# A change to a kernel

A Trainium2 kernel in Tile. Each change is traced through the code before it is run; then its result is given, and at the end why.

## The inputs

From the reference program:

~~~python
D_MODEL = 1024
BATCH = 1
SEQ = 256
DEPTH = 2
MEM_LEN = 256
LRU_WIDTH = D_MODEL // 2
LRU_BLOCKS = 8
LRU_BLOCK_DIM = LRU_WIDTH // LRU_BLOCKS
LRU_CONV = 4
LRU_C = 8.0
NSA_HEADS = 8
NSA_KV_HEADS = 2
HEAD_DIM = 64
CMP_LEN = 32
CMP_STRIDE = 16
CMP_HIDDEN = 128
SEL_BLOCK = 64
SEL_TOP = 16
WINDOW = 512
NSA_QBLOCK = 64
ROPE_THETA = 500000.0
ROT_DIM = HEAD_DIM // 4
SC_WIDTH = D_MODEL
SC_CONV = 3
XA_HEADS = 4
XA_HEAD_DIM = D_MODEL // XA_HEADS
N_GROUPS = 4
EXPERTS_PER_GROUP = 4
N_EXPERTS = N_GROUPS * EXPERTS_PER_GROUP
TOP_K = 2
D_EXPERT = D_MODEL // 2
EPS = 1e-6
NEG = -1e30
FORCE = 1e9
N_EVEN = (DEPTH + 1) // 2
N_ODD = DEPTH // 2
MIX_WIDTH = LRU_WIDTH + NSA_HEADS * HEAD_DIM
EVEN_SPLITS = (LRU_WIDTH, LRU_WIDTH, NSA_HEADS * HEAD_DIM) + (NSA_KV_HEADS * HEAD_DIM,) * 6 + (NSA_HEADS * 3,)
EVEN_PROJ = int(sum(EVEN_SPLITS))
EVEN_OFFSETS = tuple(int(o) for o in np.cumsum(EVEN_SPLITS)[:-1])
kernel_name = 'hybrid_rglru_nsa_shortconv_hmoe'
~~~

The reference program's inputs, by name, type and shape:

~~~text
x: float32 [1, 256, 1024]
mem: float32 [1, 256, 1024]
positions: int32 [1, 256]
norm_mix: float32 [2, 1024]
norm_xattn: float32 [2, 1024]
norm_mem: float32 [2, 1024]
norm_ffn: float32 [2, 1024]
norm_final: float32 [1024]
even_w_in: float32 [1, 1024, 2328]
even_w_out: float32 [1, 1024, 1024]
lru_conv_w: float32 [1, 4, 512]
lru_conv_b: float32 [1, 512]
lru_w_r: float32 [1, 8, 64, 64]
lru_b_r: float32 [1, 512]
lru_w_i: float32 [1, 8, 64, 64]
lru_b_i: float32 [1, 512]
lru_lambda: float32 [1, 512]
nsa_cmp_pos_k: float32 [1, 32, 64]
nsa_cmp_w1_k: float32 [1, 2048, 128]
nsa_cmp_w2_k: float32 [1, 128, 64]
nsa_cmp_pos_v: float32 [1, 32, 64]
nsa_cmp_w1_v: float32 [1, 2048, 128]
nsa_cmp_w2_v: float32 [1, 128, 64]
odd_w_in: float32 [1, 1024, 3072]
odd_conv_w: float32 [1, 3, 1024]
odd_w_out: float32 [1, 1024, 1024]
xa_wq: float32 [2, 1024, 1024]
xa_wk: float32 [2, 1024, 1024]
xa_wv: float32 [2, 1024, 1024]
xa_wo: float32 [2, 1024, 1024]
moe_w_group: float32 [2, 1024, 4]
moe_b_group: float32 [2, 4]
moe_w_expert: float32 [2, 1024, 16]
moe_b_expert: float32 [2, 16]
moe_w_gate: float32 [2, 16, 1024, 512]
moe_w_up: float32 [2, 16, 1024, 512]
moe_w_down: float32 [2, 16, 512, 1024]
~~~

## The kernel

This version passes the check below. Parts that the changes do not touch are left out, as marked.

~~~python
from contextlib import ExitStack, nullcontext
import numpy as np
import concourse.bass as bass
import concourse.tile as tile
from concourse import mybir
from concourse._compat import with_exitstack
F32 = mybir.dt.float32
F32R = mybir.dt.float32r
BF16 = mybir.dt.bfloat16
I32 = mybir.dt.int32
AF = mybir.ActivationFunctionType
ALU = mybir.AluOpType
AX = mybir.AxisListType
PSUM = bass.MemoryType.PSUM
D = 1024
T = 256
TT = 2
J = 8
NEG = -1e30
EPS = 1e-6
NE = 16
DE = 512
CAP = 64
NX = 7
C_GELU = 0.7978845608028654
A_GELU = 0.044715
def bits(v, n):
    m, e = np.frexp(v)
    return float(np.ldexp(np.floor(np.ldexp(m, n)), int(e) - n))
def pieces(v, n, count):
    out = []
    for _ in range(count - 1):
        p = bits(v, n)
        out.append(p)
        v -= p
    out.append(float(np.float32(v)))
    return out
TWO_PI = pieces(6.283185307179586476925286766559, 10, 5)
INV_FREQ = [float(v) for v in (500000.0 ** (-np.arange(8) / 8.0)).astype(np.float32)]
@with_exitstack
def hybrid_trunk_kernel(ctx: ExitStack, tc: tile.TileContext, x, mem, positions, norm_mix, norm_xattn,
# ... lines 42 to 47 left out
    V, S, P, G = nc.vector, nc.scalar, nc.tensor, nc.gpsimd
    const = ctx.enter_context(tc.tile_pool(name="const", bufs=1))
    act8 = ctx.enter_context(tc.tile_pool(name="act8", bufs=4))
    kvp = ctx.enter_context(tc.tile_pool(name="kvp", bufs=1))
    spl = ctx.enter_context(tc.tile_pool(name="spl", bufs=3))
    sm = ctx.enter_context(tc.tile_pool(name="sm", bufs=2))
    wpool = ctx.enter_context(tc.tile_pool(name="wpool", bufs=6))
    psum = {t: ctx.enter_context(tc.tile_pool(name="ps" + t, bufs=n, space=PSUM))
            for t, n in (("A", 3), ("B", 2), ("C", 2), ("O", 1))}
    mctx = ExitStack()
    mix = mctx.enter_context(tc.tile_pool(name="mix", bufs=1))
    def bank(tag, name="ps"):
        return psum[tag].tile([128, 512], F32, tag=tag, name=name + tag)
    def busy(w, src, n):
        ps = bank("O", "busy")
        for _ in range(n):
            P.matmul(ps[:, 0:src.free_size()], w, src, start=True, stop=True)
    def b8(name, dt=F32):
        return act8.tile([128, 2048], dt, tag="b8", name=name)
    def x8(shape, name, dt=F32):
        return extra.tile(shape, dt, tag="x", name=name)
    def first(n=4000):
        return tc.high_priority(offset=n)
    ones_b = const.tile([128, 128], BF16, name="ones_b")
    V.memset(ones_b, 1.0)
    busy(ones_b, ones_b[:, None, :].to_broadcast([128, 4, 128]), 16)
    h = const.tile([128, TT, D], F32, name="h")
    for tt in range(TT):
        nc.sync.dma_start(h[:, tt, :], x[0, tt * 128:(tt + 1) * 128, :])
    jp = mix.tile([128, 128], I32, name="jp")
    G.iota(jp, pattern=[[1, 128]], base=0, channel_multiplier=-1)
    ident = const.tile([128, 128], F32, name="ident")
    V.tensor_scalar(ident, jp, 0.0, None, op0=ALU.is_equal)
    ident_b = mix.tile([128, 128], BF16, name="ident_b")
    V.tensor_copy(ident_b, ident)
    caus_b = mix.tile([128, 128], BF16, name="caus_b")
    V.tensor_scalar(caus_b, jp, 0.0, NEG, op0=ALU.is_gt, op1=ALU.mult)
    upper_b = const.tile([128, 128], BF16, name="upper_b")
    V.tensor_scalar(upper_b, jp, 0.0, None, op0=ALU.is_gt)
    iota64 = const.tile([128, CAP], F32, name="iota64")
    G.iota(iota64, pattern=[[1, CAP]], base=1, channel_multiplier=0, allow_small_or_imprecise_dtypes=True)
    earlier = const.tile([128, 4, 4], F32, name="earlier")
    G.iota(earlier, pattern=[[1, 4], [-1, 4]], base=0, channel_multiplier=0, allow_small_or_imprecise_dtypes=True)
    V.tensor_scalar(earlier, earlier, 0.0, None, op0=ALU.is_gt)
    cm_i = mix.tile([128, TT, 15], F32, name="cm_i")
    G.iota(cm_i, pattern=[[128, TT], [-16, 15]], base=-31, channel_multiplier=1,
           allow_small_or_imprecise_dtypes=True)
    cm01 = mix.tile([128, TT, 15], F32, name="cm01")
    V.tensor_scalar(cm01, cm_i, 0.0, None, op0=ALU.is_ge)
    cmneg = mix.tile([128, TT, 15], F32, name="cmneg")
    V.tensor_scalar(cmneg, cm_i, 0.0, NEG, op0=ALU.is_lt, op1=ALU.mult)
    two_id = const.tile([128, 20], F32, name="two_id")
    V.tensor_add(two_id, ident[:, 0:20], ident[:, 64:84])
    mhalf = const.tile([128, 2], F32, name="mhalf")
    V.memset(mhalf, -0.5)
    gains = {}
    def load_gain(nm, src, l):
        t = const.tile([128, J], F32, name=f"{nm}{l}")
        nc.sync.dma_start(t, src[l].rearrange("(p j) -> p j", j=J))
        gains[nm, l] = t
    rows = mix.tile([88, 128], F32, name="rows")
# ... lines 109 to 122 left out
    def load_router(l):
        t = const.tile([128, J, 20], F32, name=f"wr{l}")
        nc.sync.dma_start(t[:, :, 0:4], moe_w_group[l].rearrange("(p j) e -> p j e", j=J))
        nc.sync.dma_start(t[:, :, 4:20], moe_w_expert[l].rearrange("(p j) e -> p j e", j=J))
        wr.append(t)
        b = const.tile([128, 20], F32, name=f"rb{l}")
        nc.sync.dma_start(b[:, 0:4], moe_b_group[l:l + 1, :].broadcast_to([128, 4]))
        nc.sync.dma_start(b[:, 4:20], moe_b_expert[l:l + 1, :].broadcast_to([128, 16]))
        rb.append(b)
        G.tensor_mul(t, t, gains["ffn", l][:, :, None].to_broadcast([128, J, 20]))
    def square_sum(src, acc, eng):
        junk = (sm if eng == "S" else mix).tile([128, 512], BF16, name="junk" + eng, tag="junk" + eng, bufs=1)
        if eng == "S":
            S.activation(junk, src, AF.Square, accum_out=acc)
        else:
            V.scalar_tensor_tensor(junk, src, 1.0, src, op0=ALU.mult, op1=ALU.mult, accum_out=acc)
    def sumsq(src, engs="SV"):
        ss = sm.tile([128, 2, TT], F32, name="ss")
        for tt in range(TT):
            for half in range(2):
                square_sum(src[:, tt, half * 512:(half + 1) * 512], ss[:, half, tt:tt + 1], engs[half])
        return ss
    ss_of_h = []
    def h_add(tt, half, ps, ss=None):
        hs = h[:, tt, half * 512:(half + 1) * 512]
        V.tensor_add(hs, hs, ps)
        if ss is not None:
            square_sum(hs, ss[:, half, tt:tt + 1], "S")
    def new_ss():
        ss = sm.tile([128, 2, TT], F32, name="ss2")
        ss_of_h.append(ss)
        return ss
    def rstd_of(ss):
        ms = sm.tile([128, TT], F32, name="ms")
        V.tensor_add(ms, ss[:, 0, :], ss[:, 1, :])
        V.tensor_scalar(ms, ms, 1.0 / D, EPS, op0=ALU.mult, op1=ALU.add)
        rs = sm.tile([128, TT], F32, name="rs")
        G.tensor_tensor(rs, ms, mhalf, op=ALU.pow)
        return rs
    def norm_T(src, ss, g, name, xs, tags="BC"):
        rs = rstd_of(ss)
        V.tensor_scalar(xs[:, 0, :], src[:, 0, :], rs[:, 0:1], None, op0=ALU.mult)
# ... lines 165 to 179 left out
    def wtile(shape, name="w"):
        return wpool.tile(shape, F32, tag="w", name=name)
    def load_cols(w2d, c0, n, jlo, jn):
        t = wtile([128, jn, n])
        nc.sync.dma_start(t, w2d.rearrange("(p j) n -> p j n", j=J)[:, jlo:jlo + jn, c0:c0 + n])
        return t
    def load_blk(w2d, c0, n, klo, kn):
        t = wtile([128, kn, n])
        nc.sync.dma_start(t, w2d.rearrange("(k p) n -> p k n", p=128)[:, klo:klo + kn, c0:c0 + n])
        return t
    def split(t):
        a, n = t.shape[1], t.shape[2]
        hi = spl.tile([128, a, n], F32R, tag="hi", name="hi")
        lo = spl.tile([128, a, n], F32R, tag="lo", name="lo")
        S.copy(hi, t)
        V.tensor_sub(lo, t, hi.bitcast(F32))
        return hi, lo
    def unit_splits(t):
        n = t.shape[2]
        per = 1024 // n
        out = []
        for s0 in range(0, t.shape[1], per):
            hi, lo = split(t[:, s0:s0 + per, :])
            out += [(hi[:, jj], lo[:, jj]) for jj in range(per)]
        return out
    def proj_T(loads, xh, xl, ps):
        for load, k0 in loads:
            parts = unit_splits(load())
            for tt in range(TT):
                sl = slice(tt * 128, (tt + 1) * 128)
                for jj, (hi, lo) in enumerate(parts):
                    k = k0 + jj
                    P.matmul(ps[tt], xh[:, k, sl], hi, start=(k == 0), stop=False)
                    P.matmul(ps[tt], xh[:, k, sl], lo, start=False, stop=False)
                    P.matmul(ps[tt], xl[:, k, sl], hi, start=False, stop=(k == J - 1))
            yield
    def proj_F(loads, xh, xl, ps):
        for load, k0 in loads:
# ... lines 218 to 237 left out
            yield
    def col_loads(w2d, c0, n=512):
        if n == 256:
            return [(lambda: load_cols(w2d, c0, n, 0, 8), 0)]
        return [(lambda j0=j0: load_cols(w2d, c0, n, j0, 4), j0) for j0 in (0, 4)]
    def blk_loads(w2d, c0):
        return [(lambda k0=k0: load_blk(w2d, c0, 512, k0, 4), k0) for k0 in (0, 4)]
    def gen_F(w2d, c0, n, xh, xl, use):
        ps = [bank("A", "F").rearrange("p (f t) -> p f t", f=2) for _ in range(n // 256)]
        for last, _ in enumerate(proj_F(col_loads(w2d, c0, n), xh, xl, ps)):
            if last == (0 if n == 256 else 1):
                for i, b in enumerate(ps):
                    use(i, b)
            yield
    def gen_T(loads, xh, xl, use):
        ps = [bank("A", "T") for _ in range(TT)]
        for last, _ in enumerate(proj_T(loads, xh, xl, ps)):
            if last == 1:
                for tt in range(TT):
                    use(tt, ps[tt])
            yield
    def run(gen, n=10 ** 6):
        for _ in range(n):
            if next(gen, 0) == 0:
                return
    kv_tiles = {}
    def gen_kv(l):
        m = kvp.tile([128, 2048], F32, tag="VM", name=f"mem{l}").rearrange("p (t d) -> p t d", t=TT)
        for tt in range(TT):
# ... lines 267 to 269 left out
        KT = kvp.tile([128, J, T], F32, tag="KT", name="KT")
        for half in range(2):
            def use(i, b):
                S.copy(KT[:, half * 4 + 2 * i:half * 4 + 2 * i + 2, :], b)
            yield from gen_F(xa_wk[l], half * 512, 512, mh, ml, use)
        VM = kvp.tile([128, TT, D], F32, tag="VM", name="VM")
        kv_tiles[l] = KT, VM
        for half in range(2):
            def use(tt, b):
                S.copy(VM[:, tt, half * 512:(half + 1) * 512], b)
            yield from gen_T(col_loads(xa_wv[l], half * 512), mh, ml, use)
    def out_proj(loads_of, xh, xl):
        ss = new_ss()
        for half in range(2):
            def use(tt, b):
                h_add(tt, half, b, ss)
            run(gen_T(loads_of(half), xh, xl, use))
    def cross_attn(l, kv, n_before, n_mid):
# ... lines 288 to 292 left out
            def use(i, b):
                S.copy(qT[:, half * 4 + 2 * i:half * 4 + 2 * i + 2, :], b)
            run(gen_F(xa_wq[l], half * 512, 512, xh, xl, use))
        run(kv, n_mid)
        KT, VM = kv_tiles[l]
        Pt = x8([128, TT, 4, T], "Pt")
        PT = x8([128, 2, 4, T], "PT")
        scale = 1.0 / 16.0
        units = [(tt, hp) for tt in range(TT) for hp in range(2)]
        sco = {}
        def score(u):
            tt, hp = units[u]
            s = sco[u] = bank("B", "s").rearrange("p (h m) -> p h m", h=2)
            for hh in range(2):
                hd = 2 * hp + hh
                for k in range(2):
                    P.matmul(s[:, hh, :], qT[:, 2 * hd + k, tt * 128:(tt + 1) * 128], KT[:, 2 * hd + k, :],
                             start=(k == 0), stop=(k == 1))
        with first():
            score(0)
            score(1)
            for u, (tt, hp) in enumerate(units):
                s = sco.pop(u)
                mx = sm.tile([128, 2], F32, name="xmx")
                V.tensor_reduce(mx, s, axis=AX.X, op=ALU.max)
                nm = sm.tile([128, 2], F32, name="xnm")
                V.tensor_scalar(nm, mx, -scale, None, op0=ALU.mult)
                su = sm.tile([128, 2], F32, name="xsu")
# ... lines 321 to 323 left out
                rc = sm.tile([128, 2], F32, name="xrc")
# ... lines 325 to 347 left out
    def route(mp, l, hT, rs, between):
        lg_ps = bank("C", "lg")[:, 0:T]
        lgT = mp.tile([128, T], F32, name="lgT", tag="s2", bufs=3)
# ... lines 351 to 360 left out
        for tt in range(TT):
            P.matmul(lp[:, tt, :], lgT[:, tt * 128:(tt + 1) * 128], two_id, start=True, stop=True)
        busy(ident, lgT, 8)
        def small(name, *shape):
            return sm.tile([128] + list(shape), F32, name=name, bufs=1)
        NG = 5 * TT
        lo = small("lo", NG, 4)
        for tt in range(TT):
# ... lines 369 to 371 left out
        scratch = mp.tile([128, 512], F32, name="scratch", tag="s2", bufs=3)
        above, ties = (scratch[:, i * 160:(i + 1) * 160].rearrange("p (g e f) -> p g e f", e=4, f=4) for i in (0, 1))
        V.tensor_tensor(ties, a, b, op=ALU.is_equal)
        V.tensor_mul(ties, ties, earlier[:, None, :, :].to_broadcast([128, NG, 4, 4]))
        V.tensor_tensor(above, a, b, op=ALU.is_gt)
        V.tensor_add(above, above, ties)
        rank = small("rank", NG, 4)
        V.tensor_reduce(rank, above, axis=AX.X, op=ALU.add)
        one, s12 = small("one", NG, 4), small("s12", NG, 4)
        V.tensor_scalar(one, rank, 0.0, None, op0=ALU.is_equal)
        V.tensor_scalar(s12, rank, 1.0, None, op0=ALU.is_le)
        def experts(x):
            return x.rearrange("p (t g) e -> p t g e", t=TT)[:, :, 1:5, :]
        def group_of(x):
            return x.rearrange("p (t g) e -> p t g e", t=TT)[:, :, 0, :]
        shape = [128, TT, 4, 4]
        gsel = group_of(one)[:, :, :, None].to_broadcast(shape)
        selb = sm.tile([128, TT, NE], BF16, name="selb", bufs=1)
# ... lines 390 to 396 left out
        posm = small("posm", TT, NE)
        V.scalar_tensor_tensor(posm, cps[:, 0:2, :], 1.0, selb, op0=ALU.add, op1=ALU.mult)
        m1, m2 = small("m1", NG), small("m2", NG)
        V.tensor_reduce(m1, lo, axis=AX.X, op=ALU.max)
# ... lines 401 to 407 left out
        V.tensor_reduce(m2, second, axis=AX.X, op=ALU.add)
        gs = small("gs", TT)
        V.tensor_reduce(gs, gx, axis=AX.X, op=ALU.add)
# ... lines 411 to 414 left out
        V.tensor_scalar(wa, m2, 1.0, None, op0=ALU.add)
# ... lines 416 to 422 left out
        G.tensor_add(two, two, first_w)
        gate = small("gate", TT, NE)
        G.tensor_tensor(gate.rearrange("p t (g e) -> p t g e", g=4), experts(two), gsel, op=ALU.mult)
        cmax = small("cmax", 1)
        V.tensor_reduce(cmax, cps[:, 2, :], axis=AX.X, op=ALU.max)
        over = sm.tile([128, 1], I32, name="over", bufs=1)
        V.tensor_scalar(over, cmax, float(-CAP), None, op0=ALU.add)
        return gate, posm, over
    def dispatch(mp, l, xs, gate, posm, e0, n):
        Pm = mp.tile([128, TT, n, CAP], F32R, name="Pm", tag="s2", bufs=3)
        PG = mp.tile([128, TT, n, CAP], F32, name="PG", tag="s2", bufs=3)
        for tt in range(TT):
            V.tensor_tensor(Pm[:, tt], iota64[:, None, :].to_broadcast([128, n, CAP]),
                            posm[:, tt, e0:e0 + n, None].to_broadcast([128, n, CAP]), op=ALU.is_equal)
            G.tensor_tensor(PG[:, tt], Pm[:, tt].bitcast(F32),
                            gate[:, tt, e0:e0 + n, None].to_broadcast([128, n, CAP]), op=ALU.mult)
        N = n * CAP
        Xg = [mp.tile([128, J, 128], F32, name="XgT", tag="XgT", bufs=2) for _ in range(n // 2)]
        per = 512 // N
        def gather(lo, hi):
            for j0 in range(lo, hi, per):
                ps = bank("B", "g").rearrange("p (j s) -> p j s", j=per)
                for jj in range(per):
                    i = 0
                    for tt in range(TT):
                        for part in xs:
                            P.matmul(ps[:, jj, :], part[:, tt, :, j0 + jj],
                                     Pm[:, tt].rearrange("p e s -> p (e s)"), start=(i == 0), stop=(i == 3))
                            i += 1
                for jj in range(per):
                    j = j0 + jj
                    for pi in range(n // 2):
                        src, g = ps[:, jj, pi * 128:(pi + 1) * 128], gains["ffn", l][:, j:j + 1]
                        if j % 2:
                            S.activation(Xg[pi][:, j, :], src, AF.Copy, scale=g)
                        else:
                            V.tensor_scalar(Xg[pi][:, j, :], src, g, None, op0=ALU.mult)
        pairs = [[X] for X in Xg]
        def rest():
            gather(J // 2, J)
            for pi in range(n // 2):
                PT = mp.tile([128, T], F32R, name="PT", bufs=2)
                gsl = mp.tile([128, 1], F32, name="gsl", bufs=3)
                pj = sm.tile([128, T], BF16, name="pj", tag="junkS", bufs=1)
                ptp = bank("C", "pt")[:, 0:T]
                for tt in range(TT):
                    P.transpose(ptp[:, tt * 128:(tt + 1) * 128],
                                PG[:, tt, 2 * pi:2 * pi + 2, :].rearrange("p e s -> p (e s)"), ident)
                V.tensor_scalar(PT, ptp, 0.0, None, op0=ALU.is_gt)
                S.activation(pj, ptp, AF.Copy, accum_out=gsl)
                pairs[pi] += [PT, gsl]
        gather(0, J // 2)
        return pairs, rest
    DOWN = [(0, D, 0, 2), (0, D, 2, 2)]
    DOWN_LAST = [(0, 512, 0, 4), (512, 512, 0, 2), (512, 512, 2, 2)]
    DOWN_ROWS = [(c0, 512, j, 1) for c0 in (0, 512) for j in range(4)]
    def pair_chunks(l, e0, step, down):
        for w3 in (moe_w_gate[l], moe_w_up[l]):
            for j0 in range(0, J, step):
                for i in range(2):
                    yield [step, DE], w3[e0 + i].rearrange("(p j) f -> p j f", j=J)[:, j0:j0 + step, :]
        w3 = [moe_w_down[l][e0 + i].rearrange("(p j) n -> p j n", j=4) for i in range(2)]
        for c0, cn, j0, jn in down:
            for i in range(2):
                yield [jn, cn], w3[i][:, j0:j0 + jn, c0:c0 + cn]
    class Stream:
        def __init__(self, chunks, ring):
            self.chunks, self.ring, self.n, self.ready = chunks, ring, 0, []
            for _ in ring:
                self.load()
        def load(self):
            c = next(self.chunks, None)
            if c is None:
                return
# ... lines 497 to 501 left out
            for i, (pool, tag) in enumerate(slot):
                t = pool.tile([128, n, cols], F32, tag=tag, name="we")
# ... lines 504 to 506 left out
        def take(self, n):
            out, self.ready = self.ready[:n], self.ready[n:]
            return out
        def used(self, n):
            for _ in range(n):
                self.load()
    class Direct:
        def __init__(self, chunks, pool):
            self.chunks, self.pool = chunks, pool
        def take(self, n):
            t = self.pool.tile([128, n, 1, 512], F32, tag="XgT", name="wov", bufs=2)
            for i in range(n):
                nc.sync.dma_start(t[:, i], next(self.chunks)[1])
            return [[t[:, i, 0, :]] for i in range(n)]
        def used(self, n):
            pass
    def expert_pair(mp, stream, pair, step, cuts, ss=None, rest=None):
        XgT = pair[0]
        acc = {}
        for nm in "gu":
            acc[nm] = bank("A", "e" + nm)
            for j0 in range(0, J, step):
                with first() if rest else nullcontext():
                    ws = stream.take(2)
                    for jj in range(step):
                        j = j0 + jj
                        for i in range(2):
                            P.matmul(acc[nm][i * 64:(i + 1) * 64, :], XgT[:, j, i * 64:(i + 1) * 64], ws[i][jj],
                                     start=(j == 0), stop=(j == J - 1))
                    stream.used(2)
                    if rest:
                        rest()
                        rest = None
        PT, gsl = pair[1:]
        hs = mp.tile([128, DE], F32, name="hs", tag="s2", bufs=3)
        S.activation(hs, acc["g"], AF.Tanh, scale=0.5)
        V.scalar_tensor_tensor(hs, hs, 1.0, acc["g"], op0=ALU.add, op1=ALU.mult)
        V.scalar_tensor_tensor(hs, hs, 0.5, acc["u"], op0=ALU.mult, op1=ALU.mult)
        hp = bank("C", "h").rearrange("p (j s) -> p j s", j=4)
        h4 = hs.rearrange("p (f j) -> p f j", j=4)
        for j in range(4):
            P.transpose(hp[:, j, :], h4[:, :, j], ident)
        hT = mp.tile([128, 4, 128], F32, name="hT", tag="s2", bufs=3)
        S.copy(hT, hp)
        py = [bank("A", "ey"), bank("O", "ey")]
        def down(nh, j, i, w):
            P.matmul(py[nh][i * 64:(i + 1) * 64, :], hT[:, j, i * 64:(i + 1) * 64], w,
                     start=(j == 0), stop=(j == 3))
        def back(nh):
            yh = mp.tile([128, 512], F32R, name="yh", tag="s2", bufs=3)
            yl = mp.tile([128, 512], F32R, name="yl", tag="s2", bufs=3)
            S.activation(yh, py[nh], AF.Copy, scale=gsl)
            V.scalar_tensor_tensor(yl, py[nh], gsl, yh.bitcast(F32), op0=ALU.mult, op1=ALU.subtract)
            for tt in range(TT):
                po = bank("B", "po")
                ts_ = slice(tt * 128, (tt + 1) * 128)
                P.matmul(po, PT[:, ts_], yh, start=True, stop=False)
                P.matmul(po, PT[:, ts_], yl, start=False, stop=True)
                h_add(tt, nh, po, ss)
        for c0, cn, j0, jn in cuts:
            ws = stream.take(2)
            halves = range(c0 // 512, (c0 + cn) // 512)
            for jj in range(jn):
                for nh in halves:
                    for i in range(2):
                        down(nh, j0 + jj, i, ws[i][jj][:, nh * 512 - c0:nh * 512 - c0 + 512])
            stream.used(2)
            if j0 + jn == 4:
                for nh in halves:
                    back(nh)
    def moe(l, ring, fill=None, n_fill=0):
        with ExitStack() as mctx:
            mp = mctx.enter_context(tc.tile_pool(name=f"moe{l}", bufs=1, reuse_waits="tile"))
            if fill is not None:
                run(fill, n_fill)
            stream = Stream((c for e in range(0, NE, 2) for c in pair_chunks(l, e, 4, DOWN_LAST if e == NE - 2 else DOWN)), ring)
            with first():
                rs = rstd_of(ss_of_h[-1])
                hT = [mp.tile([128, J // 2, T], F32, name="hTr", tag="XgT", bufs=2) for _ in range(2)]
                s4 = h.rearrange("p t (a j) -> p t a j", j=J)
                for jp2 in range(J // 2):
                    ps = bank("BC"[jp2 % 2], "n").rearrange("p (j t) -> p j t", j=2)
                    for jj in range(2):
                        for tt in range(TT):
                            P.transpose(ps[:, jj, tt * 128:(tt + 1) * 128], s4[:, tt, :, 2 * jp2 + jj], ident)
                    (S.copy if jp2 % 2 else V.tensor_copy)(hT[jp2 // 2][:, jp2 % 2 * 2:jp2 % 2 * 2 + 2, :], ps)
                xsh = b8("xsh", F32R).rearrange("p (t d) -> p t d", t=TT)
                xsl = b8("xsl", F32R).rearrange("p (t d) -> p t d", t=TT)
                V.tensor_scalar(xsh[:, 0, :], h[:, 0, :], rs[:, 0:1], None, op0=ALU.mult)
                S.activation(xsh[:, 1, :], h[:, 1, :], AF.Copy, scale=rs[:, 1:2])
                def low_part():
                    V.scalar_tensor_tensor(xsl[:, 0, :], h[:, 0, :], rs[:, 0:1], xsh[:, 0, :].bitcast(F32),
                                           op0=ALU.mult, op1=ALU.subtract)
                    for c in (slice(0, 512), slice(512, D)):
                        t = mp.tile([128, 512], F32, name="xt", tag="s2", bufs=3)
                        S.activation(t, h[:, 1, c], AF.Copy, scale=rs[:, 1:2])
                        G.tensor_sub(xsl[:, 1, c], t, xsh[:, 1, c].bitcast(F32))
                xs = [t.rearrange("p t (a j) -> p t a j", j=J) for t in (xsh, xsl)]
                gate, posm, over = route(mp, l, hT, rs, low_part)
                posm2 = sm.tile([128, TT, NE], F32, name="posm2", bufs=1)
                G.tensor_copy(posm2, posm)
            for q in range(4):
                if q == 3:
                    n_over = nc.values_load(over[0:1, 0:1])
                    with tc.If(n_over > 0):
                        with tc.For_i(0, 3, 1):
                            V.tensor_scalar(posm2, posm2, float(-CAP), None, op0=ALU.add)
                            rest = Direct((c for e in range(0, NE, 2) for c in pair_chunks(l, e, 1, DOWN_ROWS)), mp)
                            for e in range(0, NE, 2):
                                pairs, last_part = dispatch(mp, l, xs, gate, posm2, e, 2)
                                last_part()
                                expert_pair(mp, rest, pairs[0], 1, DOWN_ROWS)
                with first(4000 if q == 0 else 1000):
                    pairs, last_part = dispatch(mp, l, xs, gate, posm, 4 * q, 4)
                    if q:
                        last_part()
                for pi, pair in enumerate(pairs):
                    last = q == 3 and pi == 1
                    expert_pair(mp, stream, pair, 4, DOWN_LAST if last else DOWN, new_ss() if last else None,
                                last_part if q == pi == 0 else None)
    def even_mixer(kv_fill):
        w = even_w_in[0]
        load_gain("mix", norm_mix, 0)
        xh, xl = norm_T(h, sumsq(h), gains["mix", 0], "x", kvp.tile([128, TT, D], F32, tag="KT", name="xs"))
        Xp = mix.tile([128, 2, 2, 128], F32, name="Xp")
        def use_kc(i, ps):
            for kv in range(2):
                for g in range(2):
                    for par in range(2):
                        (V.tensor_copy if par else S.copy)(Xp[par * 64:(par + 1) * 64, kv, g, :],
                                                           ps[g * 64:(g + 1) * 64, kv, par::2])
        run(gen_F(w, 1536, 256, xh, xl, use_kc))
        wgl = mix.tile([128, J, 24], F32, name="wgl")
        nc.sync.dma_start(wgl, w.rearrange("(p j) n -> p j n", j=J)[:, :, 2304:2328])
        load_rows()
        pos_i = mix.tile([128, TT], I32, name="pos_i")
        nc.sync.dma_start(pos_i, positions[0].rearrange("(t p) -> p t", p=128))
        w2 = {}
        for nm, src in (("k", nsa_cmp_w2_k), ("v", nsa_cmp_w2_v)):
            t = mix.tile([128, 64], F32, name=f"w2{nm}")
            nc.sync.dma_start(t, src[0])
            w2[nm] = t
        kv_tm = mix.tile([128, TT, 512], F32, name="kv_tm")
        run(gen_T(col_loads(w, 1792), xh, xl, lambda tt, b: S.copy(kv_tm[:, tt, :], b)))
        glh = mix.tile([128, J, 24], F32R, name="glh")
        gll = mix.tile([128, J, 24], F32R, name="gll")
# ... lines 653 to 659 left out
        glT = mix.tile([24, T], F32, name="glT")
# ... lines 661 to 671 left out
        pf = mix.tile([128, TT], F32, name="pf", bufs=1)
        V.tensor_copy(pf, pos_i)
        def t16(name):
            return mix.tile([128, TT, 8], F32, name=name, bufs=1)
# ... lines 676 to 680 left out
        def rint(o, i, sc):
            V.tensor_scalar(o, i, sc, magic, op0=ALU.mult, op1=ALU.add)
            V.tensor_scalar(o, o, -magic, None, op0=ALU.add)
# ... lines 684 to 686 left out
        def red(kk, f):
            V.scalar_tensor_tensor(r, kk, -f, r, op0=ALU.mult, op1=ALU.add)
# ... lines 689 to 703 left out
        V.tensor_tensor(kt, kt, r, op=ALU.max)
        V.tensor_scalar(kt, kt, -1.0, 1.5707963267948966, op0=ALU.mult, op1=ALU.add)
        S.activation(cs, kt, AF.Sin)
        q_tm = mix.tile([128, TT, 512], F32, name="q_tm", tag="qtm")
        def use_q(tt, b):
            S.copy(q_tm[:, tt, :].rearrange("p (hh g d) -> p g hh d", g=2, hh=4),
                   b.rearrange("p (g hh d) -> p g hh d", g=2, hh=4))
        run(gen_T(col_loads(w, 1024), xh, xl, use_q))
        kcT = mix.tile([128, 15], F32, name="kcT")
        vc = mix.tile([15, 2, 64], F32, name="vc")
        for kv in range(2):
            Xq = mix.tile([128, 16, 2, 15], F32, name="Xq", tag="Pu", bufs=2)
# ... lines 716 to 725 left out
            hcT = mix.tile([128, 30], F32, name="hcT")
            t1 = mix.tile([128, 30], F32, name="ht1")
# ... lines 728 to 745 left out
        qr = mix.tile([128, TT, 512], F32, name="qr", tag="qr")
        G.tensor_copy(qr.rearrange("p t (h d) -> p (t h) d", d=64)[:, :, 16:],
                      q_tm.rearrange("p t (h d) -> p (t h) d", d=64)[:, :, 16:])
        rt = [mix.tile([128, 8, 8], F32, name=f"rt{i}", bufs=1) for i in range(4)]
        def rope(srcs, dsts, tt, n):
            a, b = srcs
            shp = [128, n, 8]
            c_b = cs[:, tt, None, :].to_broadcast(shp)
            s_b = sn[:, tt, None, :].to_broadcast(shp)
            tl = [t[:, 0:n, :] for t in rt]
            V.tensor_mul(tl[0], a, c_b)
            V.tensor_mul(tl[1], b, s_b)
            V.tensor_mul(tl[2], b, c_b)
            V.tensor_mul(tl[3], a, s_b)
            V.tensor_sub(dsts[0], tl[0], tl[1])
            V.tensor_add(dsts[1], tl[2], tl[3])
        qnT = mix.tile([128, 4, T], F32, name="qnT")
        qrT = mix.tile([128, 4, T], F32, name="qrT")
        kT = mix.tile([128, 2, T], F32, name="kT")
        for tt in range(TT):
# ... lines 766 to 781 left out
        gates = mix.tile([128, TT, 8, 3], F32, name="gates")
        gp = bank("C", "tp")[:, 0:48]
        for tt in range(TT):
            P.transpose(gp[:, tt * 24:(tt + 1) * 24], glT[:, tt * 128:(tt + 1) * 128], ident[0:24, 0:24])
        gates2 = gates.rearrange("p t h b -> p (t h b)")
        S.activation(gates2, gp, AF.Tanh, scale=0.5)
        V.tensor_scalar(gates2, gates2, 0.5, 0.5, op0=ALU.mult, op1=ALU.add)
        xlr = mix.tile([128, 4, T + 3], F32, name="xlr", tag="xlr")
# ... lines 790 to 792 left out
        on = mix.tile([128, 4, T], F32, name="on")
        for tt in range(TT):
            ts_ = slice(tt * 128, (tt + 1) * 128)
            O4 = bank("O", "O").rearrange("p (h t) -> p h t", h=4)
            Pc = mix.tile([128, 2, 4, 15], F32, name="Pc")
# ... lines 798 to 804 left out
            mx = mix.tile([128, 8], F32, name="cmx", bufs=2)
# ... lines 806 to 808 left out
            su = mix.tile([128, 8], F32, name="csu", bufs=2)
# ... lines 810 to 814 left out
            for g in range(2):
# ... lines 816 to 818 left out
                PcT = mix.tile([15, 4, 128], F32, name="PcT", tag="PTu", bufs=2)
# ... lines 820 to 822 left out
            N = 128 * (tt + 1)
            units = [(br, h0) for br in range(2) for h0 in range(0, 4, nh)]
            for ui, (br, h0) in enumerate(units):
                Pu = mix.tile([128, 2, nh, N], F32, name="Pu", tag="Pu", bufs=2)
# ... lines 827 to 835 left out
                mx = mix.tile([128, 2, nh], F32, name="smx", tag="smx", bufs=2)
                for g in range(2):
                    V.tensor_reduce(mx[:, g, :], ss[g], axis=AX.X, op=ALU.max)
                nm = mix.tile([128, 2, nh], F32, name="snm", tag="snm", bufs=2)
                V.tensor_scalar(nm, mx, -sc, None, op0=ALU.mult)
                su = mix.tile([128, 2, nh], F32, name="ssu", tag="ssu", bufs=2)
# ... lines 842 to 848 left out
                for g in range(2):
# ... lines 850 to 854 left out
                    PT = mix.tile([128, tt + 1, nh, 128], F32, name="PTu", tag="PTu", bufs=2)
# ... lines 856 to 862 left out
        def t4(name):
            return mix.tile([128, 4], F32, name=name, bufs=1)
        ax, y, z, z2, pl, sp2 = (t4(n) for n in ("spa", "spy", "spz", "spz2", "spp", "sp2"))
        V.tensor_scalar(ax, lam, -1.0, None, op0=ALU.mult)
        V.tensor_tensor(y, ax, lam, op=ALU.min)
        ee = t4("spe")
        V.memset(ee, 2.718281828459045)
        G.tensor_tensor(y, ee, y, op=ALU.pow)
        V.tensor_scalar(z, y, 2.0, None, op0=ALU.add)
# ... lines 872 to 879 left out
        V.tensor_scalar(ax, ax, 0.0, None, op0=ALU.max)
        V.scalar_tensor_tensor(sp2, z, 2.0, ax, op0=ALU.mult, op1=ALU.add)
        V.tensor_scalar(sp2, sp2, 2.0, None, op0=ALU.mult)
        hb = mix.tile([128, 8], F32, name="hb", bufs=1)
        V.tensor_scalar(hb, RT[:, 20:28], 0.5, None, op0=ALU.mult)
        bd = {}
        for nm, src in (("r", lru_w_r), ("i", lru_w_i)):
            t = mix.tile([128, 4, 128], F32, name=f"bd{nm}")
# ... lines 888 to 892 left out
        gel = mix.tile([128, 4, T], F32, name="gel")
        run(gen_F(w, 512, 512, xh, xl, lambda i, b: S.copy(gel[:, 2 * i:2 * i + 2, :], b)))
        xc = mix.tile([128, 4, T], F32, name="xc", tag="qr")
        tr = mix.tile([128, 4, T], F32, name="tr")
        ti = mix.tile([128, 4, T], F32, name="ti")
        rc = mix.tile([128, 4, T], F32, name="rc", tag="qtm")
        tg = mix.tile([128, 4, T], F32, name="tg", tag="xlr")
# ... lines 900 to 904 left out
        for b in range(4):
            ps = bank("A", "lg").rearrange("p (f t) -> p f t", f=2)
            for i, nm in enumerate("ri"):
                P.matmul(ps[:, i, :], bd[nm][:, b, :], xc[:, b, :], start=True, stop=True)
            for i, dst in enumerate((tr, ti)):
                S.activation(dst[:, b, :], ps[:, i, :], AF.Tanh, bias=hb[:, 4 * i + b:4 * i + b + 1], scale=0.5)
            S.activation(tr[:, b, :], tr[:, b, :], AF.Tanh, bias=sp2[:, b:b + 1], scale=sp2[:, b:b + 1])
            G.tensor_scalar(rc[:, b, :], tr[:, b, :], 1.0, None, op0=ALU.add)
            V.reciprocal(rc[:, b, :], rc[:, b, :])
            G.tensor_mul(tr[:, b, :], tr[:, b, :], rc[:, b, :])
            G.tensor_mul(rc[:, b, :], rc[:, b, :], tr[:, b, :])
            V.scalar_tensor_tensor(ti[:, b, :], ti[:, b, :], 1.0, xc[:, b, :], op0=ALU.add, op1=ALU.mult)
            G.tensor_scalar(tr[:, b, :], tr[:, b, :], -2.0, 1.0, op0=ALU.mult, op1=ALU.add)
        S.activation(tg, gel, AF.Square)
        G.tensor_scalar(tg, tg, A_GELU, 1.0, op0=ALU.mult, op1=ALU.add)
        G.tensor_mul(tg, tg, gel)
        S.activation(tg, tg, AF.Tanh, scale=C_GELU)
        G.tensor_scalar(tg, tg, 1.0, None, op0=ALU.add)
        G.tensor_mul(tg, tg, gel)
        run(kv_fill, 2)
        S.activation(rc, rc, AF.Sqrt)
        yh = b8("yh", F32R).rearrange("p (f t) -> p f t", f=J)
        yl = b8("yl", F32R).rearrange("p (f t) -> p f t", f=J)
        for b in range(4):
            V.tensor_mul(ti[:, b, :], ti[:, b, :], rc[:, b, :])
            V.tensor_tensor_scan(xc[:, b, :], tr[:, b, :], ti[:, b, :], 0.0, op0=ALU.mult, op1=ALU.add)
            V.scalar_tensor_tensor(xc[:, b, :], xc[:, b, :], 0.5, tg[:, b, :], op0=ALU.mult, op1=ALU.mult)
            S.copy(yh[:, b, :], xc[:, b, :])
# ... lines 933 to 936 left out
        def loads(half):
            c0 = half * 512
            def attn_rows():
                b = wtile([128, 4, 512])
                for g in range(2):
                    nc.sync.dma_start(b[g * 64:(g + 1) * 64], even_w_out[0, 512 + g * 256:768 + g * 256, c0:c0 + 512]
                                      .rearrange("(k d) n -> d k n", d=64))
                return b
            return [(lambda: load_blk(even_w_out[0], c0, 512, 0, 4), 0), (attn_rows, 4)]
# ... lines 946 to 969 left out
            def use_b(i, ps):
                y2 = yc[:, 2 * i:2 * i + 2, :]
                fs = slice(4 * half + 2 * i, 4 * half + 2 * i + 2)
                V.tensor_mul(y2, y2, ps)
                S.copy(yh[:, fs, :], y2)
                V.tensor_sub(yl[:, fs, :], y2, yh[:, fs, :].bitcast(F32))
            run(gen_F(w, c0, 512, xh, xl, use_b))
        out_proj(lambda half: blk_loads(odd_w_out[0], half * 512), yh, yl)
    RT = const.tile([128, 88], F32, name="RT")
# ... lines 979 to 981 left out
    extra = ctx.enter_context(tc.tile_pool(name="extra", bufs=NX, reuse_waits="tile"))
    load_gain("xat", norm_xattn, 0)
    load_gain("ffn", norm_ffn, 0)
    load_router(0)
    cross_attn(0, kv0, 2, 2)
    x, b = [[(extra, "x")]], [[(act8, "b8")]]
    ring = (x * (NX - 3) + b + [[(kvp, "KT")]] + x * 2 + [[(kvp, "VM")]] + x + b + [[(wpool, "w")]] * 6
            + [[(spl, "hi"), (spl, "lo")]] * 3)
    moe(0, ring)
    load_gain("mem", norm_mem, 1)
    kv1 = gen_kv(1)
    load_gain("mix", norm_mix, 1)
    load_gain("xat", norm_xattn, 1)
    load_gain("ffn", norm_ffn, 1)
    load_router(1)
    odd_mixer(kv1, 1)
    cross_attn(1, kv1, 4, 4)
    moe(1, ring)
    with first():
        gf = extra.tile([128, D], F32, name="gf", tag="x")
        nc.sync.dma_start(gf, norm_final.rearrange("(a d) -> a d", a=1).broadcast_to([128, D]))
    hg = [spl.tile([128, D], F32, name="hg", tag=t) for t in ("hi", "lo")]
    quarters = [(half, tt, slice(half * 512, (half + 1) * 512)) for half in range(2) for tt in range(TT)]
    for n, (half, tt, sl) in enumerate(quarters):
        (V if n == 3 else G).tensor_mul(hg[tt][:, sl], h[:, tt, sl], gf[:, sl])
    rs = rstd_of(ss_of_h[-1])
    for half, tt, sl in quarters:
# ... lines 1009 to 1013 left out
_INS = ['x', 'mem', 'positions', 'norm_mix', 'norm_xattn', 'norm_mem', 'norm_ffn', 'norm_final', 'even_w_in',
# ... lines 1015 to 1018 left out
_OUTS = [((1, 256, 1024), 'float32')]
def kernel(**inputs):
# ... lines 1021 to 1024 left out
    for name in _INS:
        a = np.ascontiguousarray(inputs[name])
        arrays[f"in_{name}_dram"] = a
        args.append(nc.dram_tensor(f"in_{name}_dram", a.shape, mybir.dt.from_np(a.dtype), kind="ExternalInput").ap())
    for i, (shape, dtype) in enumerate(_OUTS):
        dt = mybir.dt.from_np(np.dtype(dtype))
        args.append(nc.dram_tensor(f"out_{i}_dram", shape, dt, kind="ExternalOutput").ap())
# ... lines 1032 to 1036 left out
~~~

## The check

Each version is built for the chip and then run in the instruction-level simulator with its race detector on. The run must end, and the outputs must be finite and agree with the reference within bounds. A version can fail by a data race, a semaphore race, a deadlock, NaN or inf, wrong values, a read of memory that it has not written, or a refusal by the build. The simulator fills memory that was never written with NaN and refuses most reads of bytes that still belong to an earlier tile. Tile gives a tile its slot at its first write; tiles of one tag take their slots in the order in which the code first writes them, while other ready work may be reordered; a deadlock over slots is found when the kernel is built. The race detector takes semaphore waits and drains, with what follows from them, as order. Queue order serves between TensorE's matmuls and transposes, except in the row-tile case below; on another engine it does not order a compute instruction's write after an earlier compute instruction's read, whatever the distance. It also counts as data races, when nothing orders them, two engines on one PSUM bank and 32-partition quadrant, reads included; two matmuls from different row tiles of one tiling mode into one bank and quadrant; and two Pool instructions in which different Q7 cores both read or both write the same 16 partitions, the cores being counted from each operand's start partition. A wait on an engine's compute instruction covers its earlier compute instructions. Most reads of SBUF or PSUM bytes last written under another tensor's name are refused, padding included.

## Change 1, to the kernel above

~~~diff
--- before.py
+++ after.py
@@ -7,6 +7,7 @@
 F32 = mybir.dt.float32
 F32R = mybir.dt.float32r
 BF16 = mybir.dt.bfloat16
+F16 = mybir.dt.float16
 I32 = mybir.dt.int32
 AF = mybir.ActivationFunctionType
 ALU = mybir.AluOpType
@@ -22,6 +23,7 @@
 DE = 512
 CAP = 64
 NX = 7
+SCALE = 1024.0
 C_GELU = 0.7978845608028654
 A_GELU = 0.044715
 def bits(v, n):
@@ -129,7 +131,9 @@
         nc.sync.dma_start(b[:, 0:4], moe_b_group[l:l + 1, :].broadcast_to([128, 4]))
         nc.sync.dma_start(b[:, 4:20], moe_b_expert[l:l + 1, :].broadcast_to([128, 16]))
         rb.append(b)
-        G.tensor_mul(t, t, gains["ffn", l][:, :, None].to_broadcast([128, J, 20]))
+        g = gains["ffn", l]
+        G.tensor_mul(t, t, g[:, :, None].to_broadcast([128, J, 20]))
+        G.tensor_scalar(g, g, 1.0 / SCALE, None, op0=ALU.mult)
     def square_sum(src, acc, eng):
         junk = (sm if eng == "S" else mix).tile([128, 512], BF16, name="junk" + eng, tag="junk" + eng, bufs=1)
         if eng == "S":
@@ -429,12 +433,12 @@
         V.tensor_scalar(over, cmax, float(-CAP), None, op0=ALU.add)
         return gate, posm, over
     def dispatch(mp, l, xs, gate, posm, e0, n):
-        Pm = mp.tile([128, TT, n, CAP], F32R, name="Pm", tag="s2", bufs=3)
+        Pm = mp.tile([128, TT, n, CAP], F16, name="Pm", tag="s2", bufs=3)
         PG = mp.tile([128, TT, n, CAP], F32, name="PG", tag="s2", bufs=3)
         for tt in range(TT):
             V.tensor_tensor(Pm[:, tt], iota64[:, None, :].to_broadcast([128, n, CAP]),
                             posm[:, tt, e0:e0 + n, None].to_broadcast([128, n, CAP]), op=ALU.is_equal)
-            G.tensor_tensor(PG[:, tt], Pm[:, tt].bitcast(F32),
+            G.tensor_tensor(PG[:, tt], Pm[:, tt],
                             gate[:, tt, e0:e0 + n, None].to_broadcast([128, n, CAP]), op=ALU.mult)
         N = n * CAP
         Xg = [mp.tile([128, J, 128], F32, name="XgT", tag="XgT", bufs=2) for _ in range(n // 2)]
@@ -477,14 +481,23 @@
     DOWN_LAST = [(0, 512, 0, 4), (512, 512, 0, 2), (512, 512, 2, 2)]
     DOWN_ROWS = [(c0, 512, j, 1) for c0 in (0, 512) for j in range(4)]
     def pair_chunks(l, e0, step, down):
+        parts = []
         for w3 in (moe_w_gate[l], moe_w_up[l]):
-            for j0 in range(0, J, step):
-                for i in range(2):
-                    yield [step, DE], w3[e0 + i].rearrange("(p j) f -> p j f", j=J)[:, j0:j0 + step, :]
+            parts.append([([step, DE], w3[e0 + i].rearrange("(p j) f -> p j f", j=J)[:, j0:j0 + step, :])
+                          for j0 in range(0, J, step) for i in range(2)])
         w3 = [moe_w_down[l][e0 + i].rearrange("(p j) n -> p j n", j=4) for i in range(2)]
-        for c0, cn, j0, jn in down:
-            for i in range(2):
-                yield [jn, cn], w3[i][:, j0:j0 + jn, c0:c0 + cn]
+        parts.append([([jn, cn], w3[i][:, j0:j0 + jn, c0:c0 + cn]) for c0, cn, j0, jn in down for i in range(2)])
+        return parts
+    def chunks_in_turn(l):
+        for e in range(0, NE, 2):
+            yield from sum(pair_chunks(l, e, 1, DOWN_ROWS), [])
+    def chunks_ahead(l):
+        down = []
+        for e in range(0, NE, 2):
+            gate, up, next_down = pair_chunks(l, e, 4, DOWN_LAST if e == NE - 2 else DOWN)
+            yield from gate + down + up
+            down = next_down
+        yield from down
     class Stream:
         def __init__(self, chunks, ring):
             self.chunks, self.ring, self.n, self.ready = chunks, ring, 0, []
@@ -537,17 +550,21 @@
                     if rest:
                         rest()
                         rest = None
+                if nm == "g" and j0 + step in (J // 2, J):
+                    yield
         PT, gsl = pair[1:]
         hs = mp.tile([128, DE], F32, name="hs", tag="s2", bufs=3)
         S.activation(hs, acc["g"], AF.Tanh, scale=0.5)
         V.scalar_tensor_tensor(hs, hs, 1.0, acc["g"], op0=ALU.add, op1=ALU.mult)
         V.scalar_tensor_tensor(hs, hs, 0.5, acc["u"], op0=ALU.mult, op1=ALU.mult)
+        yield
         hp = bank("C", "h").rearrange("p (j s) -> p j s", j=4)
         h4 = hs.rearrange("p (f j) -> p f j", j=4)
         for j in range(4):
             P.transpose(hp[:, j, :], h4[:, :, j], ident)
         hT = mp.tile([128, 4, 128], F32, name="hT", tag="s2", bufs=3)
         S.copy(hT, hp)
+        yield
         py = [bank("A", "ey"), bank("O", "ey")]
         def down(nh, j, i, w):
             P.matmul(py[nh][i * 64:(i + 1) * 64, :], hT[:, j, i * 64:(i + 1) * 64], w,
@@ -579,7 +596,7 @@
             mp = mctx.enter_context(tc.tile_pool(name=f"moe{l}", bufs=1, reuse_waits="tile"))
             if fill is not None:
                 run(fill, n_fill)
-            stream = Stream((c for e in range(0, NE, 2) for c in pair_chunks(l, e, 4, DOWN_LAST if e == NE - 2 else DOWN)), ring)
+            stream = Stream(chunks_ahead(l), ring)
             with first():
                 rs = rstd_of(ss_of_h[-1])
                 hT = [mp.tile([128, J // 2, T], F32, name="hTr", tag="XgT", bufs=2) for _ in range(2)]
@@ -590,40 +607,58 @@
                         for tt in range(TT):
                             P.transpose(ps[:, jj, tt * 128:(tt + 1) * 128], s4[:, tt, :, 2 * jp2 + jj], ident)
                     (S.copy if jp2 % 2 else V.tensor_copy)(hT[jp2 // 2][:, jp2 % 2 * 2:jp2 % 2 * 2 + 2, :], ps)
-                xsh = b8("xsh", F32R).rearrange("p (t d) -> p t d", t=TT)
-                xsl = b8("xsl", F32R).rearrange("p (t d) -> p t d", t=TT)
-                V.tensor_scalar(xsh[:, 0, :], h[:, 0, :], rs[:, 0:1], None, op0=ALU.mult)
-                S.activation(xsh[:, 1, :], h[:, 1, :], AF.Copy, scale=rs[:, 1:2])
+                xsb = act8.tile([128, 2, TT, D], F16, tag="b8", name="xs")
+                xsh, xsl = xsb[:, 0], xsb[:, 1]
+                rsx = sm.tile([128, TT], F32, name="rsx")
+                V.tensor_scalar(rsx, rs, SCALE, None, op0=ALU.mult)
+                V.tensor_scalar(xsh[:, 0, :], h[:, 0, :], rsx[:, 0:1], None, op0=ALU.mult)
+                S.activation(xsh[:, 1, :], h[:, 1, :], AF.Copy, scale=rsx[:, 1:2])
                 def low_part():
-                    V.scalar_tensor_tensor(xsl[:, 0, :], h[:, 0, :], rs[:, 0:1], xsh[:, 0, :].bitcast(F32),
+                    V.scalar_tensor_tensor(xsl[:, 0, :], h[:, 0, :], rsx[:, 0:1], xsh[:, 0, :],
                                            op0=ALU.mult, op1=ALU.subtract)
                     for c in (slice(0, 512), slice(512, D)):
                         t = mp.tile([128, 512], F32, name="xt", tag="s2", bufs=3)
-                        S.activation(t, h[:, 1, c], AF.Copy, scale=rs[:, 1:2])
-                        G.tensor_sub(xsl[:, 1, c], t, xsh[:, 1, c].bitcast(F32))
-                xs = [t.rearrange("p t (a j) -> p t a j", j=J) for t in (xsh, xsl)]
+                        S.activation(t, h[:, 1, c], AF.Copy, scale=rsx[:, 1:2])
+                        G.tensor_sub(xsl[:, 1, c], t, xsh[:, 1, c])
+                xs = [xsb[:, i].rearrange("p t (a j) -> p t a j", j=J) for i in range(2)]
                 gate, posm, over = route(mp, l, hT, rs, low_part)
                 posm2 = sm.tile([128, TT, NE], F32, name="posm2", bufs=1)
                 G.tensor_copy(posm2, posm)
-            for q in range(4):
-                if q == 3:
-                    n_over = nc.values_load(over[0:1, 0:1])
-                    with tc.If(n_over > 0):
-                        with tc.For_i(0, 3, 1):
-                            V.tensor_scalar(posm2, posm2, float(-CAP), None, op0=ALU.add)
-                            rest = Direct((c for e in range(0, NE, 2) for c in pair_chunks(l, e, 1, DOWN_ROWS)), mp)
-                            for e in range(0, NE, 2):
-                                pairs, last_part = dispatch(mp, l, xs, gate, posm2, e, 2)
-                                last_part()
-                                expert_pair(mp, rest, pairs[0], 1, DOWN_ROWS)
-                with first(4000 if q == 0 else 1000):
-                    pairs, last_part = dispatch(mp, l, xs, gate, posm, 4 * q, 4)
-                    if q:
-                        last_part()
-                for pi, pair in enumerate(pairs):
-                    last = q == 3 and pi == 1
-                    expert_pair(mp, stream, pair, 4, DOWN_LAST if last else DOWN, new_ss() if last else None,
-                                last_part if q == pi == 0 else None)
+            def overflow():
+                n_over = nc.values_load(over[0:1, 0:1])
+                with tc.If(n_over > 0):
+                    with tc.For_i(0, 3, 1):
+                        V.tensor_scalar(posm2, posm2, float(-CAP), None, op0=ALU.add)
+                        rest = Direct(chunks_in_turn(l), mp)
+                        for e in range(0, NE, 2):
+                            pairs, last_part = dispatch(mp, l, xs, gate, posm2, e, 2)
+                            last_part()
+                            run(expert_pair(mp, rest, pairs[0], 1, DOWN_ROWS))
+            def experts():
+                for q in range(4):
+                    with first() if q == 0 else nullcontext():
+                        pairs, last_part = dispatch(mp, l, xs, gate, posm, 4 * q, 4)
+                        if q:
+                            last_part()
+                    for pi, pair in enumerate(pairs):
+                        last = q == 3 and pi == 1
+                        yield expert_pair(mp, stream, pair, 4, DOWN_LAST if last else DOWN, new_ss() if last else None,
+                                          last_part if q == pi == 0 else None)
+            pairs = experts()
+            cur = next(pairs)
+            run(cur, 3)
+            for n in range(1, NE // 2):
+                if n == 6:
+                    overflow()
+                nxt = next(pairs)
+                if n % 2:
+                    run(nxt, 1)
+                run(cur, 1)
+                run(nxt, 1 + (n + 1) % 2)
+                run(cur)
+                run(nxt, 1)
+                cur = nxt
+            run(cur)
     def even_mixer(kv_fill):
         w = even_w_in[0]
         load_gain("mix", norm_mix, 0)
@@ -880,6 +915,8 @@
         V.tensor_scalar(ax, ax, 0.0, None, op0=ALU.max)
         V.scalar_tensor_tensor(sp2, z, 2.0, ax, op0=ALU.mult, op1=ALU.add)
         V.tensor_scalar(sp2, sp2, 2.0, None, op0=ALU.mult)
+        sp4 = t4("sp4")
+        V.tensor_scalar(sp4, sp2, -2.0, None, op0=ALU.mult)
         hb = mix.tile([128, 8], F32, name="hb", bufs=1)
         V.tensor_scalar(hb, RT[:, 20:28], 0.5, None, op0=ALU.mult)
         bd = {}
@@ -908,13 +945,11 @@
                 P.matmul(ps[:, i, :], bd[nm][:, b, :], xc[:, b, :], start=True, stop=True)
             for i, dst in enumerate((tr, ti)):
                 S.activation(dst[:, b, :], ps[:, i, :], AF.Tanh, bias=hb[:, 4 * i + b:4 * i + b + 1], scale=0.5)
-            S.activation(tr[:, b, :], tr[:, b, :], AF.Tanh, bias=sp2[:, b:b + 1], scale=sp2[:, b:b + 1])
-            G.tensor_scalar(rc[:, b, :], tr[:, b, :], 1.0, None, op0=ALU.add)
-            V.reciprocal(rc[:, b, :], rc[:, b, :])
-            G.tensor_mul(tr[:, b, :], tr[:, b, :], rc[:, b, :])
-            G.tensor_mul(rc[:, b, :], rc[:, b, :], tr[:, b, :])
+            S.activation(rc[:, b, :], tr[:, b, :], AF.Tanh, bias=sp2[:, b:b + 1], scale=sp2[:, b:b + 1])
+            S.activation(tr[:, b, :], tr[:, b, :], AF.Exp, bias=sp4[:, b:b + 1], scale=sp4[:, b:b + 1])
             V.scalar_tensor_tensor(ti[:, b, :], ti[:, b, :], 1.0, xc[:, b, :], op0=ALU.add, op1=ALU.mult)
-            G.tensor_scalar(tr[:, b, :], tr[:, b, :], -2.0, 1.0, op0=ALU.mult, op1=ALU.add)
+            for _ in range(2):
+                V.scalar_tensor_tensor(rc[:, b, :], tr[:, b, :], 1.0, rc[:, b, :], op0=ALU.add, op1=ALU.mult)
         S.activation(tg, gel, AF.Square)
         G.tensor_scalar(tg, tg, A_GELU, 1.0, op0=ALU.mult, op1=ALU.add)
         G.tensor_mul(tg, tg, gel)
@@ -922,7 +957,7 @@
         G.tensor_scalar(tg, tg, 1.0, None, op0=ALU.add)
         G.tensor_mul(tg, tg, gel)
         run(kv_fill, 2)
-        S.activation(rc, rc, AF.Sqrt)
+        S.activation(rc, rc, AF.Sqrt, scale=0.25)
         yh = b8("yh", F32R).rearrange("p (f t) -> p f t", f=J)
         yl = b8("yl", F32R).rearrange("p (f t) -> p f t", f=J)
         for b in range(4):
@@ -985,7 +1020,7 @@
     load_router(0)
     cross_attn(0, kv0, 2, 2)
     x, b = [[(extra, "x")]], [[(act8, "b8")]]
-    ring = (x * (NX - 3) + b + [[(kvp, "KT")]] + x * 2 + [[(kvp, "VM")]] + x + b + [[(wpool, "w")]] * 6
+    ring = (x * (NX - 3) + b + [[(kvp, "KT")]] + x * 2 + [[(kvp, "VM")]] + x + b * 2 + [[(wpool, "w")]] * 6
             + [[(spl, "hi"), (spl, "lo")]] * 3)
     moe(0, ring)
     load_gain("mem", norm_mem, 1)
~~~

### Trace

**Step 1, the hunks in order.**
- Constants: `F16`, `SCALE = 1024.0`.
- `load_router`: after the router product, `g` is multiplied by 1/1024 in place.
- `dispatch`: `Pm` becomes F16 (tag s2, 3 slots); `PG` reads it without a bitcast.
- `pair_chunks` returns three lists; `chunks_in_turn` and `chunks_ahead` are new.
- `expert_pair` becomes a generator with four yields.
- `moe`: `xsb` is one F16 tile [128,2,2,1024] (tag b8); `rsx` is new; `overflow`, `experts` and an interleaved driver replace the loop.
- LRU: `sp4`, an Exp, `rc` formed differently, Sqrt with scale 0.25.
- Ring: one more b8 entry.

**Step 2, the scaled gain.** Does anything need the old `g` after the in-place write? `G.tensor_mul(t, t, g...)` comes first; Tile tracks the write after the read. Printed later uses are the two scalings in `gather`, which want g/1024. Part of `route` is left out; its weights `wr` already hold the full gain.

**Step 3, range of F16.** A row normalised over 1024 elements has squares summing to at most 1024, so each value is at most 32. Times 1024 that is 32768, below 65504. The low part holds the rounding remainder, at most about 8 in size. `Pm` holds exactly 0 or 1, so high plus low summed in fp32 PSUM gives about 22 bits. Both matmul operands are F16. Values close well, with no infinity.

**Step 4, operands.** `Pm[:, tt]` F16 and `gate` F32 enter a GpSimd product in SBUF. The VectorE remainder reads F32 and F16, writing F16 in SBUF. No PSUM write is narrow, and none of these has an accumulator output. `xsb[:, 0]` and `xsb[:, 1]` are wholly written by the two high writes and by `low_part`, under the same tile name, before the first gather. `rsx` is written before all its readers.

**Step 5, b8 slots.** `xsb` takes 2*2*1024*2 = 8192 bytes, equal to 2048 F32. Formerly two b8 tiles plus two in the ring; now one plus three. With 4 slots, the three ring loads come first, then `xsb`; a fourth ring load waits for the first ring tile's use. The count fits.

**Step 6, chunk order against consumption.** `chunks_ahead` gives G0 U0 G1 D0 U1 G2 D1 U2 ... G7 D6 U7 D7. `run(cur, 3)` takes G0 and U0, stopping after `hs`. At n=1: `run(nxt,1)` takes half of G1, `run(cur,1)` makes hT0, `run(nxt,1)` the other half, `run(cur)` takes D0, `run(nxt,1)` U1. At n=2: hT1, both halves of G2, D1, U2. At n=7: G7, D6, U7, then the final `run(cur)` takes the six D7 chunks. Total 7*12+14 = 98 on both sides. The split inside `Stream.load` is left out; chunk shapes are unchanged.

**Step 7, PSUM.** Tag A first writes run g1, ey0, u1, g2, ey1, u2. Before g1, `hs` has read g0 and u0. Live at u1: g1, ey0, u1, three banks. g2 reuses ey0's bank after `back`. Tag O has one `ey` at a time. The with-blocks of `first()` close before each yield.

**Step 8, PT with two slots.** At n=2 `dispatch` runs `last_part` while pair 1 has not used PT1. PT2 takes PT0's slot; does PT3 close a cycle? PT3 waits for pair 1's `po` matmuls. These need hp (C: ptp for pair 3 holds one bank, ptp for pair 2 is free after its reads, so hp fits), hT1 (s2: hs1 and PG are released by transposes, Pm by `gather`, and none of these needs PT3), g2 and ey1 in A, then yh and yl. None depends on PT3. `gsl` has three slots: gsl1, gsl2, gsl3. No cycle.

**Step 9, XgT and s2 in dispatch.** At even n the current pair stands after its up matmuls, so both XgT slots become free. s2 holds hs, Pm, PG: three of three. `gather` releases Pm, the transposes release PG, and hT follows.

**Step 10, overflow block at n=6.** hs5 and PT5 stay live across it, leaving two s2 slots and one PT slot. Pm and PG fit in two. With `DOWN_ROWS`, `back(0)` comes while hT is still needed for columns 512 on: hs5, hT and yh fill three slots, and yl needs a fourth. Is that a deadlock? yl waits for hT's release, which needs the `down(1, ...)` matmuls. Those need `wov` tiles (tag XgT, released by earlier down matmuls), hT and bank O, none of them from yl. These matmuls are other ready work inside the same block and may be placed ahead of the yl matmul. So the chain ends without a cycle, though it leans on reordering. PT is needed once per expert pair, so one slot serves.

**Step 11, sum of squares.** `new_ss()` is made at n=7; pair 6's `h_add` precedes pair 7's `back` in code and on `h`, so the squares see the final `h`. The overflow additions come earlier still.

**Step 12, LRU algebra.** With u = tanh(sp2(1+tr)), the old decay (1-u)/(1+u) equals exp(-2·sp2(1+tr)); `sp4` = -2·sp2 gives that. 1+a = 2/(1+u), so two products give 4u/(1+u)², and scale 0.25 restores u/(1+u)². `rc` reads `tr` before the Exp overwrites it, an order Tile keeps. `sp4` is written before the loop, and all four b slices of `rc` precede the Sqrt.

**Step 13, weighing.** No printed line gives a fault certain on every schedule. The riskiest new access is yl's slot in the overflow body beside the live hs5; `down(1, ...)`, which needs nothing from yl, closes it. Should that reordering not be available, the build would report a slot deadlock. The forecast is a pass, with deadlock as the main alternative.

Verdict before the run: it passes the check (chance of passing: 77 in 100).

### Result

The version deadlocked.

~~~text
DeadlockException: Deadlock detected!
Tile Pm_3615 (needed by I-3601, BassTileConditionalBlock from kernel.py::629) is waiting for a slot of tag 's2' of pool 'moe0' (bufs=3); only 1 of that tag's slots is held (by hs_3590), but this control-flow block can't start until as many are free as its body uses.
Tile we_5435 (needed by I-5436, InstDMACopy from kernel.py::517) is waiting for a slot of tag 'KT' of pool 'kvp' (bufs=1); all of that tag's slots are held by we_3396.
Tile we_5437 (needed by I-5438, InstDMACopy from kernel.py::517) is waiting for a slot of tag 'x' of pool 'extra' (bufs=7); all of that tag's slots are held by we_3408, we_3410, we_3422, we_3539, we_3574, we_3576, we_3586.
Tile we_5449 (needed by I-5450, InstDMACopy from kernel.py::517) is waiting for a slot of tag 'VM' of pool 'kvp' (bufs=1); all of that tag's slots are held by we_3420.
Tile we_5463 (needed by I-5464, InstDMACopy from kernel.py::517) is waiting for a slot of tag 'b8' of pool 'act8' (bufs=4); all of that tag's slots are held by we_3457, we_3459, we_3588, xs_2639.
Tile we_5475 (needed by I-5476, InstDMACopy from kernel.py::517) is waiting for a slot of tag 'w' of pool 'wpool' (bufs=6); all of that tag's slots are held by we_3469, we_3471, we_3486, we_3488, we_3505, we_3507.
If the tiles on a line above must be live at the same time, raise bufs= for their tag or give some of them another tag.
  line 1067, in kernel: with tile.TileContext(nc) as tc:
~~~

## Trying a fix

The conditional block from line 629, overflow()'s tc.If, needs as many free s2 slots as its body uses. The message says that one slot of three, held by hs_3590, keeps it out; the we_ lines are loads queued behind it. At n == 6 the driver calls overflow() while cur, pair 5, stands at the yield after its hs. The transposes that release hs are traced after the block and cannot enter it. PT and gsl of pair 5 are live there too, so another s2 slot alone would not serve. The change's early n == 6 call set this off. Pair 5 has to finish first, but Stream then holds gate 6 before down 5, so the chunk order must turn with it. The other turns cross no block and stay interleaved.

~~~diff
--- before.py
+++ after.py
@@ -496,5 +496,5 @@
         for e in range(0, NE, 2):
             gate, up, next_down = pair_chunks(l, e, 4, DOWN_LAST if e == NE - 2 else DOWN)
-            yield from gate + down + up
+            yield from (down + gate if e == 12 else gate + down) + up
             down = next_down
         yield from down
@@ -650,4 +650,5 @@
             for n in range(1, NE // 2):
                 if n == 6:
+                    run(cur)
                     overflow()
                 nxt = next(pairs)
~~~

With pair 5 finished, its hs, PT, gsl and PSUM banks are released before the block, as in the passing kernel. The stream reads D5, G6, U6, and the total stays 98 chunks; later run(cur) calls on the spent generator return at once. The main new risk is a mismatched chunk, which e == 12 excludes for pair 6. What remains is a numeric or race fault elsewhere in the change that the build failure hid. Chance of passing: 87 in 100.

The patched version passed the check.

The run confirms that letting pair 5 finish before `overflow()`, with the chunk order turned to match, clears the deadlock; it was not run on a chip. The patch cures the fault for the check. It gives up the overlap of the tail of pair 5 with the dispatch of `q == 3` and the gate chunks of pair 6. That `PT` and `gsl` would also block is inferred, as no run gave `s2` another slot. The printed code shows no second place to mend.

## Why change 1 failed

A conditional block is admitted as a unit, with the slots of the tiles first written in its body free at entry. What keeps `hs` held is the order within tag C: `hp` of pair 5 is coded after the body's `ptp` and `hp`, so its transposes likely cannot go ahead of the block. Before the change the block stood ahead of the `dispatch` of `q == 3`, with every earlier `expert_pair` complete.

On a chip. The build stops while the instructions are being ordered, so no program exists and nothing reaches a chip.

The trace in hindsight. Step 10 went wrong. It saw that "hs5 and PT5 stay live across it, leaving two s2 slots and one PT slot", then scheduled the body tile by tile in what was left ("Pm and PG fit in two"). It assumed that the block may start with part of its slots and wait for more inside. The escape by reordering `down(1, ...)` inside the body never came into play.

The same step closed PT with "one slot serves". The body makes eight `PT` tiles under `bufs=2` while PT5 is live, so by the same rule that tag would likely block too; the message names only `s2` for the block.

Step 13 repeated the error when it said that no printed line gives a fault certain on every schedule. Its worry about `yl` beside a live `hs5` does not arise in the patched version, where pair 5 is finished before the block. The chunk total of 98 in step 6 recounts correctly, and the patched order keeps it.

To carry over. When a software-pipelined loop is wrapped around a Tile conditional block, list every tile still live at the block's entry and compare, per tag, the slots left free with all those that the tiles first written in the body use. A tile whose last reader is coded after the block counts as held there, unless that reader can be placed ahead of the block.
